# A change to a kernel

A Trainium2 kernel in Tile. Each change is traced through the code before it is run; then its result is given, and at the end why.

## The inputs

From the reference program:

~~~python
D_MODEL = 1024
BATCH = 1
SEQ = 512
DEPTH = 1
HEAD_DIM = 64
N_DIFF_HEADS = (D_MODEL // 2) // (2 * HEAD_DIM)
N_DIL_HEADS = (D_MODEL // 2) // HEAD_DIM
DIFF_WIDTH = N_DIFF_HEADS * 2 * HEAD_DIM
DIL_WIDTH = N_DIL_HEADS * HEAD_DIM
MIX_WIDTH = DIFF_WIDTH + DIL_WIDTH
D_FF = 256 * ((8 * D_MODEL // 3 + 255) // 256)
DILATED_CONFIGS = ((128, 1), (512, 4), (2048, 16))
NUM_BUCKETS = 32
MAX_DISTANCE = 2048
N_BIAS_COLS = 2 * N_DIFF_HEADS + N_DIL_HEADS
Q_BLOCK = 128
EPS = 1e-6
kernel_name = 'hybrid_diffattn_dilated_macaron'
_drawn_inputs = setup_inputs
def setup_inputs(seed: int = 0) -> dict:
    key = jax.random.key(seed)
    ks = jax.random.split(key, 20)
    f32 = jnp.float32
    nrm = lambda k, shape, scale: jax.random.normal(k, shape, f32) * scale
    gain = lambda k, shape: 1.0 + 0.05 * jax.random.normal(k, shape, f32)
    return {
        'x': jax.random.normal(ks[0], (BATCH, SEQ, D_MODEL), f32),
        'ffn1_norm': gain(ks[1], (DEPTH, D_MODEL)),
        'ffn1_w_gate': nrm(ks[2], (DEPTH, D_MODEL, D_FF), D_MODEL ** -0.5),
        'ffn1_w_up': nrm(ks[3], (DEPTH, D_MODEL, D_FF), D_MODEL ** -0.5),
        'ffn1_w_down': nrm(ks[4], (DEPTH, D_FF, D_MODEL), D_FF ** -0.5),
        'mix_norm': gain(ks[5], (DEPTH, D_MODEL)),
        'w_in': nrm(ks[6], (DEPTH, D_MODEL, 3 * MIX_WIDTH), D_MODEL ** -0.5),
        'lambda_q1': nrm(ks[7], (DEPTH, HEAD_DIM), 0.1),
        'lambda_k1': nrm(ks[8], (DEPTH, HEAD_DIM), 0.1),
        'lambda_q2': nrm(ks[9], (DEPTH, HEAD_DIM), 0.1),
        'lambda_k2': nrm(ks[10], (DEPTH, HEAD_DIM), 0.1),
        'subln_gain': gain(ks[11], (DEPTH, 2 * HEAD_DIM)),
        'w_out': nrm(ks[12], (DEPTH, MIX_WIDTH, D_MODEL), MIX_WIDTH ** -0.5),
        'ffn2_norm': gain(ks[13], (DEPTH, D_MODEL)),
        'ffn2_w_gate': nrm(ks[14], (DEPTH, D_MODEL, D_FF), D_MODEL ** -0.5),
        'ffn2_w_up': nrm(ks[15], (DEPTH, D_MODEL, D_FF), D_MODEL ** -0.5),
        'ffn2_w_down': nrm(ks[16], (DEPTH, D_FF, D_MODEL), D_FF ** -0.5),
        'rel_bias': nrm(ks[17], (NUM_BUCKETS, N_BIAS_COLS), 0.3),
        'final_norm': gain(ks[18], (D_MODEL,)),
    }
def setup_inputs(seed=0):
    import zlib
    import numpy as np
    out = dict(_drawn_inputs(seed))
    spreads = {}
    factors = {'lambda_k1': 25.056,
     'lambda_q2': 27.944,
     'lambda_k2': 42.028,
     'ffn2_norm': 3.125,
     'lambda_q1': 8.0,
     'mix_norm': 3.91}
    for name, (base, spread) in spreads.items():
        noise = np.random.default_rng([zlib.crc32(name.encode()), seed]).standard_normal(out[name].shape)
        drawn = base * np.exp(spread * noise) if base else spread * noise
        out[name] = __import__('jax').numpy.asarray(drawn.astype(out[name].dtype))
    for name, factor in factors.items():
        out[name] = (out[name] * factor).astype(out[name].dtype)
    return out
~~~

## The kernel

This version passes the check below.

~~~python
import math
from contextlib import ExitStack
import numpy as np
import concourse.bacc as _bacc
import concourse.bass as bass
import concourse.tile as _tile
from concourse import mybir
from concourse._compat import with_exitstack
from concourse.bass_utils import run_bass_kernel_spmd as _run
from concourse.masks import make_identity
F32 = mybir.dt.float32
F32R = mybir.dt.float32r
I32 = mybir.dt.int32
AF = mybir.ActivationFunctionType
ALU = mybir.AluOpType
AX = mybir.AxisListType
P = 128
S = 512
D = 1024
FF = 2816
KD = D // P
JF = FF // P
HD = 64
NQ = S // P
EPS = 1e-6
LAM0 = 0.8 - 0.6 * math.exp(-0.3 * 0)
NB = 32
MAXD = 2048
RL = 640
BIG = 1.0e30
LAM_MAX = 1.0e30
F32_MAX = 3.4028234e38
PSUM = bass.MemoryType.PSUM
DRAM = bass.MemoryType.DRAM
OFF = [0, 128, 384, 768]
@with_exitstack
def tile_macaron(ctx: ExitStack, tc, xT, wgu1, wd1, wqk, wv, wo, wgu2, wd2,
                 smalls, lams, relb, onehot, addc, out):
    nc = tc.nc
    V, A, G, T = nc.vector, nc.scalar, nc.gpsimd, nc.tensor
    cp = ctx.enter_context(tc.tile_pool(name="cp", bufs=1))
    sl = ctx.enter_context(tc.tile_pool(name="sl", bufs=1))
    wp = ctx.enter_context(tc.tile_pool(name="wp", bufs=3))
    tp = ctx.enter_context(tc.tile_pool(name="tp", bufs=2))
    sp = ctx.enter_context(tc.tile_pool(name="sp", bufs=4))
    pp = ctx.enter_context(tc.tile_pool(name="pp", bufs=4, space=PSUM))
    dp = ctx.enter_context(tc.tile_pool(name="dp", bufs=1, space=DRAM))
    def slot(i, nm, dt=F32):
        return sl.tile([P, S], dt, tag=f"slot{i}", name=nm)
    def mm_bank(nm):
        return pp.tile([P, S], F32, tag="mm", name=nm, bufs=4)
    x = [cp.tile([P, S], F32, tag=f"x{k}", name=f"x{k}") for k in range(KD)]
    xh = [cp.tile([P, S], F32R, tag=f"xh{k}", name=f"xh{k}") for k in range(KD)]
    xl = [cp.tile([P, S], F32R, tag=f"xl{k}", name=f"xl{k}") for k in range(KD)]
    sq = cp.tile([P, S], F32, tag="sq", name="sq")
    sm = cp.tile([P, 4 * KD + 1], F32, tag="sm", name="sm")
    def load_w(src, nm, n=1024):
        raw = wp.tile([P, 1024], F32, tag="raw", name=f"raw_{nm}")
        nc.sync.dma_start(raw[:, :n], src)
        h = wp.tile([P, 1024], F32R, tag="wh", name=f"wh_{nm}")
        l = wp.tile([P, 1024], F32R, tag="wl", name=f"wl_{nm}")
        return raw, h, l
    def split_w(raw, h, l, a, b):
        A.copy(h[:, a:b], raw[:, a:b])
        V.tensor_tensor(l[:, a:b], raw[:, a:b], h[:, a:b].bitcast(F32), op=ALU.subtract)
    def get_w(src, nm, n=1024):
        raw, h, l = load_w(src, nm, n)
        split_w(raw, h, l, 0, n)
        return h, l
    def mm3(po, wh, wl, mh, ml, first, last):
        T.matmul(po, wh, mh, start=first, stop=False)
        T.matmul(po, wh, ml, start=False, stop=False)
        T.matmul(po, wl, mh, start=False, stop=last)
    def split_x(k, norm):
        g = sm[:, norm * KD + k:norm * KD + k + 1]
        A.activation(xh[k][:], x[k][:], AF.Copy, scale=g)
        V.scalar_tensor_tensor(xl[k][:], x[k][:], g, xh[k][:].bitcast(F32),
                               op0=ALU.mult, op1=ALU.subtract)
    def square_x(k):
        if k == 0:
            A.activation(sq[:], x[k][:], AF.Square)
        else:
            t = tp.tile([P, S], F32, tag="ob", name=f"sqt{k}")
            A.activation(t[:], x[k][:], AF.Square)
            G.tensor_tensor(sq[:], sq[:], t[:], op=ALU.add)
    def rsqrt_small(v, n, nm):
        yi = sp.tile([P, n], I32, tag=f"yi{n}", name=f"yi_{nm}")
        V.tensor_single_scalar(yi[:], v.bitcast(I32), 1, op=ALU.logical_shift_right)
        V.tensor_scalar(yi[:], yi[:], -1.0, float(0x5F3759DF), op0=ALU.mult, op1=ALU.add)
        y = yi[:].bitcast(F32)
        t = sp.tile([P, n], F32, tag=f"yt{n}", name=f"yt_{nm}")
        for _ in range(3):
            V.scalar_tensor_tensor(t[:], y, -0.5, y, op0=ALU.mult, op1=ALU.mult)
            V.tensor_tensor(t[:], t[:], v, op=ALU.mult)
            V.scalar_tensor_tensor(y, t[:], 1.5, y, op0=ALU.add, op1=ALU.mult)
        return y
    def rstd(nm):
        ps = pp.tile([P, S], F32, tag="s", name=f"st_{nm}", bufs=2)
        for i in range(NQ):
            T.matmul(ps[:, i:i + 1], sq[:, i * P:(i + 1) * P], ones_d[:, 0:1],
                     start=True, stop=True)
        v = sp.tile([P, NQ], F32, tag="nv", name=f"nv_{nm}")
        V.tensor_scalar_add(v[:], ps[:, :NQ], EPS)
        y = rsqrt_small(v[:], NQ, nm)
        col = sp.tile([P, NQ], F32, tag="rcol", name=f"rcol_{nm}")
        V.tensor_copy(col[:], y)
        dg_ = tp.tile([P, S], F32, tag="ptb", name=f"dg_{nm}")
        dg = dg_[:].rearrange("p (i q) -> p i q", i=NQ)
        for i in range(NQ):
            V.tensor_scalar_mul(dg[:, i, :], ident[:], col[:, i:i + 1])
        pb = pp.tile([P, S], F32, tag="s", name=f"bc_{nm}", bufs=2)
        T.matmul(pb[:], ones_m[:], dg_[:], start=True, stop=True)
        bc = cp.tile([P, S], F32, tag="rbc", name=f"rbc_{nm}")
        V.tensor_copy(bc[:], pb[:])
        return bc, col
    def ffn(wgu, wd, bc_fn, nm, first=None):
        ah, al = [], []
        bc = None
        for j in range(JF):
            pg = mm_bank(f"pg{nm}{j}")
            pu = mm_bank(f"pu{nm}{j}")
            for hf in range(2):
                if j == 0 and first is not None:
                    wh, wl = first(hf)
                else:
                    wh, wl = get_w(wgu[j, hf], f"gu{nm}{j}_{hf}")
                for kk in range(4):
                    k = hf * 4 + kk
                    for c, pt in ((0, pg), (1, pu)):
                        o = kk * 256 + c * P
                        mm3(pt[:], wh[:, o:o + P], wl[:, o:o + P], xh[k][:], xl[k][:],
                            k == 0, k == KD - 1)
            if bc is None:
                bc, _ = bc_fn()
            t1 = tp.tile([P, S], F32, tag="ptb", name=f"t1{nm}{j}")
            V.tensor_tensor(t1[:], pg[:], bc[:], op=ALU.mult)
            A.activation(t1[:], t1[:], AF.Silu)
            t2 = tp.tile([P, S], F32, tag="ob", name=f"t2{nm}{j}")
            V.tensor_tensor(t2[:], pu[:], bc[:], op=ALU.mult)
            V.tensor_tensor(t2[:], t2[:], t1[:], op=ALU.mult)
            h = slot(j, f"ah{nm}{j}", F32R)
            l = slot(JF + j, f"al{nm}{j}", F32R)
            A.copy(h[:], t2[:])
            V.tensor_tensor(l[:], t2[:], h[:].bitcast(F32), op=ALU.subtract)
            ah.append(h)
            al.append(l)
        for m in range(KD):
            po = mm_bank(f"pd{nm}{m}")
            for c0 in range(0, JF, 8):
                n = min(8, JF - c0)
                wh, wl = get_w(wd[m, :, c0 * P:(c0 + n) * P], f"d{nm}{m}_{c0}", n * P)
                for kk in range(n):
                    k = c0 + kk
                    o = kk * P
                    mm3(po[:], wh[:, o:o + P], wl[:, o:o + P], ah[k][:], al[k][:],
                        k == 0, k == JF - 1)
            V.scalar_tensor_tensor(x[m][:], po[:], 0.5, x[m][:], op0=ALU.mult, op1=ALU.add)
            yield m
    nc.scalar.dma_start(sm[:], smalls)
    firsts = []
    for hf in range(2):
        raw = wp.tile([P, 1024], F32, tag="raw", name=f"raw_f{hf}")
        h = wp.tile([P, 1024], F32R, tag="wh", name=f"wh_f{hf}")
        l = wp.tile([P, 1024], F32R, tag="wl", name=f"wl_f{hf}")
        for kk in range(4):
            k = hf * 4 + kk
            nc.sync.dma_start(x[k][:], xT[k * P:(k + 1) * P, :])
            nc.sync.dma_start(raw[:, kk * 256:(kk + 1) * 256], wgu1[0, hf, :, kk * 256:(kk + 1) * 256])
            split_x(k, 0)
            split_w(raw, h, l, kk * 256, (kk + 1) * 256)
        firsts.append((h, l))
    ident = cp.tile([P, P], F32, tag="ident", name="ident")
    make_identity(nc, ident)
    ones_m = cp.tile([P, P], F32, tag="ones", name="ones_m")
    G.memset(ones_m[:], 1.0)
    ones_d = cp.tile([P, 1], F32, tag="onesd", name="ones_d")
    G.memset(ones_d[:], 1.0 / D)
    for k in range(KD):
        square_x(k)
    for m in ffn(wgu1, wd1, lambda: rstd("n1"), "a", first=lambda hf: firsts[hf]):
        split_x(m, 1)
        square_x(m)
    oh = tp.tile([P, 1280], F32, tag="pr0", name="oh")[:NB, :RL]
    nc.scalar.dma_start(oh, onehot)
    rb = sp.tile([NB, 16], F32, tag="rb", name="rb", bufs=1)
    nc.scalar.dma_start(rb[:], relb)
    ac = tp.tile([P, 1280], F32, tag="pr1", name="ac")[:16, :RL]
    nc.scalar.dma_start(ac, addc)
    bv = tp.tile([P, 1280], F32, tag="pr0", name="bv")[:16, :RL]
    for c0 in (0, 320):
        pb = pp.tile([P, S], F32, tag="s", name=f"pbias{c0}", bufs=2)
        T.matmul(pb[:16, :320], rb[:], oh[:, c0:c0 + 320], start=True, stop=True)
        V.tensor_tensor(bv[:, c0:c0 + 320], ac[:, c0:c0 + 320], pb[:16, :320], op=ALU.subtract)
    dt_ = dp.tile([16, P, RL], F32, name="bias_rows")
    nc.scalar.dma_start(dt_[:], bv.rearrange("h (o r) -> h o r", o=1).to_broadcast([16, P, RL]))
    def strip(h, i):
        b = slot(8 + i, f"strip{h}")
        ap = dt_[h, 0:1, :]
        nc.sync.dma_start(b[:], bass.AP(tensor=ap.tensor, offset=ap.offset + P - 1,
                                        ap=[[RL - 1, P], [1, S]]))
        return b
    lt = tp.tile([P, S], F32, tag="ob", name="lt")[:, :4 * HD].rearrange("p (a d) -> p a d", a=4)
    nc.scalar.dma_start(lt.rearrange("p a d -> p (a d)"), lams.to_broadcast([P, 4 * HD]))
    lp = tp.tile([P, S], F32, tag="ob", name="lp")[:, :2 * HD].rearrange("p (a d) -> p a d", a=2)
    V.tensor_tensor(lp, lt[:, 0:2, :], lt[:, 2:4, :], op=ALU.mult)
    ls = sp.tile([P, 2], F32, tag="ls", name="ls", bufs=1)
    V.reduce_sum(ls[:], lp, axis=AX.X)
    A.activation(ls[:], ls[:], AF.Exp)
    nlam = sp.tile([P, 1], F32, tag="nlam", name="nlam", bufs=1)
    V.tensor_tensor(nlam[:], ls[:, 1:2], ls[:, 0:1], op=ALU.subtract)
    V.tensor_scalar_add(nlam[:], nlam[:], -LAM0)
    keep = sp.tile([P, 1], F32, tag="keep", name="keep", bufs=1)
    V.tensor_tensor(keep[:], nlam[:], nlam[:], op=ALU.subtract)
    V.tensor_scalar(nlam[:], nlam[:], LAM_MAX, -LAM_MAX, op0=ALU.min, op1=ALU.max)
    V.tensor_tensor(nlam[:], nlam[:], keep[:], op=ALU.add)
    kap = sp.tile([P, 1], F32, tag="kap", name="kap", bufs=1)
    V.tensor_scalar_mul(kap[:], nlam[:], -1.0)
    V.tensor_tensor(kap[:], kap[:], nlam[:], op=ALU.max)
    V.tensor_scalar_max(kap[:], kap[:], 1.0)
    V.reciprocal(kap[:], kap[:])
    kap_eps = sp.tile([P, 1], F32, tag="kape", name="kap_eps", bufs=1)
    V.tensor_scalar(kap_eps[:], kap[:], EPS, kap[:], op0=ALU.mult, op1=ALU.mult)
    kap_top = sp.tile([P, 1], F32, tag="kapt", name="kap_top", bufs=1)
    V.tensor_scalar(kap_top[:], kap[:], F32_MAX, kap[:], op0=ALU.mult, op1=ALU.mult)
    sub8 = sp.tile([P, 1], F32, tag="sub8", name="sub8", bufs=1)
    V.tensor_scalar_mul(sub8[:], sm[:, 4 * KD:4 * KD + 1], 1.0 - LAM0)
    bc_m = {}
    def mix_stats():
        if not bc_m:
            bc_m["bc"], bc_m["col"] = rstd("n2")
    vt = [[None] * NQ for _ in range(2)]
    def proj_v(vi):
        ps = [mm_bank(f"pv{vi}{i}") for i in range(NQ)]
        for c in range(4):
            wh, wl = get_w(wv[vi, :, c * 1024:(c + 1) * 1024], f"v{vi}{c}")
            for kk in range(2):
                k = 2 * c + kk
                o = kk * S
                for i in range(NQ):
                    xs = slice(i * P, (i + 1) * P)
                    T.matmul(ps[i][:], xh[k][:, xs], wh[:, o:o + S], start=k == 0, stop=False)
                    T.matmul(ps[i][:], xl[k][:, xs], wh[:, o:o + S], start=False, stop=False)
                    T.matmul(ps[i][:], xh[k][:, xs], wl[:, o:o + S], start=False, stop=k == KD - 1)
        for i in range(NQ):
            v = slot(vi * 4 + i, f"v{vi}{i}")
            A.activation(v[:], ps[i][:], AF.Copy, scale=bc_m["col"][:, i:i + 1])
            vt[vi][i] = v
    qk = {}
    def proj_qk(u):
        pq = mm_bank(f"pq{u}")
        pk = mm_bank(f"pk{u}")
        for hf in range(2):
            wh, wl = get_w(wqk[u, hf], f"qk{u}{hf}")
            for kk in range(4):
                k = hf * 4 + kk
                for c, pt in ((0, pq), (1, pk)):
                    o = kk * 256 + c * P
                    mm3(pt[:], wh[:, o:o + P], wl[:, o:o + P], xh[k][:], xl[k][:],
                        k == 0, k == KD - 1)
        mix_stats()
        bc = bc_m["bc"]
        b0 = 28 + (u % 2) * 8
        tq = slot(b0, f"tq{u}")
        V.scalar_tensor_tensor(tq[:], pq[:], -(HD ** -0.5), bc[:], op0=ALU.mult, op1=ALU.mult)
        tk = slot(b0 + 1, f"tk{u}")
        V.tensor_tensor(tk[:], pk[:], bc[:], op=ALU.mult)
        q0 = slot(b0 + 2, f"q0{u}", F32R)
        q1 = slot(b0 + 3, f"q1{u}", F32R)
        k0 = slot(b0 + 4, f"k0{u}", F32R)
        k1 = slot(b0 + 5, f"k1{u}", F32R)
        kl = slot(b0 + 6, f"kl{u}", F32R)
        lo, hi = slice(0, 64), slice(64, 128)
        A.copy(q0[lo, :], tq[lo, :])
        V.tensor_tensor(q0[hi, :], tq[lo, :], q0[lo, :].bitcast(F32), op=ALU.subtract)
        A.copy(k0[lo, :], tk[lo, :])
        A.copy(k0[hi, :], tk[lo, :])
        V.tensor_tensor(kl[lo, :], tk[lo, :], k0[lo, :].bitcast(F32), op=ALU.subtract)
        A.copy(q1[hi, :], tq[hi, :])
        V.tensor_tensor(q1[lo, :], tq[hi, :], q1[hi, :].bitcast(F32), op=ALU.subtract)
        A.copy(k1[hi, :], tk[hi, :])
        A.copy(k1[lo, :], tk[hi, :])
        V.tensor_tensor(kl[hi, :], tk[hi, :], k1[hi, :].bitcast(F32), op=ALU.subtract)
        qk[u] = (q0, q1, k0, k1, kl)
    mh, ml = [], []
    def attention(u):
        q0, q1, k0, k1, kl = qk[u]
        diff = u < 4
        st = [strip(2 * u + m, (u % 2) * 2 + m) for m in range(2)]
        pr = [tp.tile([P, 1280], F32, tag=f"pr{m}", name=f"pr{u}{m}") for m in range(2)]
        mx = sp.tile([P, 2, NQ], F32, tag="mx", name=f"mx{u}")
        lsum = sp.tile([P, 2, NQ], F32, tag="lsum", name=f"ls{u}")
        for m, qs, ks, base in ((0, q0, k0, 0), (1, q1, k1, 64)):
            for i in range(NQ):
                w = (i + 1) * P
                n = max(w, 256)
                ps = pp.tile([P, S], F32, tag="s", name=f"sc{u}{m}{i}", bufs=2)
                qi = slice(i * P, (i + 1) * P)
                T.matmul(ps[:, :n], qs[:, qi], ks[:, :n], start=True, stop=False)
                T.matmul(ps[:, :n], qs[base:base + 64, qi], kl[base:base + 64, :n],
                         start=False, stop=True)
                pi = pr[m][:, OFF[i]:OFF[i] + w]
                V.tensor_tensor_reduce(out=pi, in0=ps[:, :w], in1=st[m][:, S - w:],
                                       op0=ALU.add, op1=ALU.min, scale=1.0, scalar=3.0e38,
                                       accum_out=mx[:, m, i:i + 1])
                A.activation(pi, pi, AF.Exp, scale=-1.0, bias=mx[:, m, i:i + 1],
                             accum_out=lsum[:, m, i:i + 1])
        rl = sp.tile([P, 2, NQ], F32, tag="rl", name=f"rl{u}")
        V.reciprocal(rl[:], lsum[:])
        if diff:
            cc = sp.tile([P, NQ], F32, tag="cc", name=f"cc{u}")
            V.scalar_tensor_tensor(cc[:], lsum[:, 0, :], nlam[:], rl[:, 1, :],
                                   op0=ALU.mult, op1=ALU.mult)
            cs = sp.tile([P, NQ], F32, tag="cs", name=f"cs{u}")
            V.tensor_scalar_mul(cs[:], rl[:, 0, :], kap[:])
            for i in range(NQ):
                ri = slice(OFF[i], OFF[i] + (i + 1) * P)
                V.scalar_tensor_tensor(pr[0][:, ri], pr[1][:, ri], cc[:, i:i + 1], pr[0][:, ri],
                                       op0=ALU.mult, op1=ALU.add)
        po = mm_bank(f"po{u}")
        po3 = po[:].rearrange("p (i d) -> p i d", i=NQ)
        vi = 0 if diff else 1
        fo = (u % 4) * P
        for m in range(1 if diff else 2):
            for i in range(NQ):
                w = (i + 1) * P
                pt = pp.tile([P, S], F32, tag="t", name=f"pt{u}{m}{i}", bufs=2)
                for k in range(i + 1):
                    T.transpose(pt[:, k * P:(k + 1) * P],
                                pr[m][:, OFF[i] + k * P:OFF[i] + (k + 1) * P], ident[:])
                ptb = tp.tile([P, S], F32, tag="ptb", name=f"ptb{u}{m}{i}", bufs=2)
                A.copy(ptb[:, :w], pt[:, :w])
                d0, dn = (0, P) if diff else (m * HD, HD)
                for k in range(i + 1):
                    T.matmul(po3[:, i, d0:d0 + dn], ptb[:, k * P:(k + 1) * P],
                             vt[vi][k][:, fo + d0:fo + d0 + dn], start=k == 0, stop=k == i)
        ob_ = tp.tile([P, S], F32, tag="ob", name=f"ob{u}")
        ob = ob_[:].rearrange("p (i d) -> p i d", i=NQ)
        if diff:
            ss = sp.tile([P, NQ], F32, tag="ss", name=f"ss{u}")
            for i in range(NQ):
                A.activation(ob[:, i, :], po3[:, i, :], AF.Square, scale=cs[:, i:i + 1],
                             accum_out=ss[:, i:i + 1])
            f = sp.tile([P, NQ, 1], F32, tag="f", name=f"f{u}")
            f2 = f[:].rearrange("p i o -> p (i o)")
            V.scalar_tensor_tensor(f2, ss[:], kap_top[:], cs[:], op0=ALU.is_le, op1=ALU.mult)
            V.tensor_scalar(ss[:], ss[:], 1.0 / P, kap_eps[:], op0=ALU.mult, op1=ALU.add)
            y = rsqrt_small(ss[:], NQ, f"a{u}")
            V.tensor_tensor(f2, f2, y, op=ALU.mult)
            V.tensor_tensor(ob, po3, f[:].to_broadcast([P, NQ, P]), op=ALU.mult)
        else:
            for m in range(2):
                V.tensor_tensor(ob[:, :, m * HD:(m + 1) * HD], po3[:, :, m * HD:(m + 1) * HD],
                                rl[:, m, :].rearrange("p (i o) -> p i o", o=1).to_broadcast([P, NQ, HD]),
                                op=ALU.mult)
        ot = pp.tile([P, S], F32, tag="t", name=f"ot{u}", bufs=2)
        for i in range(NQ):
            T.transpose(ot[:, i * P:(i + 1) * P], ob[:, i, :], ident[:])
        h = slot(12 + 2 * u, f"mh{u}", F32R)
        l = slot(13 + 2 * u, f"ml{u}", F32R)
        if diff:
            A.activation(h[:], ot[:], AF.Copy, scale=sub8[:])
            V.scalar_tensor_tensor(l[:], ot[:], sub8[:], h[:].bitcast(F32),
                                   op0=ALU.mult, op1=ALU.subtract)
        else:
            A.copy(h[:], ot[:])
            V.tensor_tensor(l[:], ot[:], h[:].bitcast(F32), op=ALU.subtract)
        mh.append(h)
        ml.append(l)
    proj_qk(0)
    proj_v(0)
    proj_qk(1)
    attention(0)
    proj_qk(2)
    attention(1)
    proj_v(1)
    proj_qk(3)
    attention(2)
    proj_qk(4)
    attention(3)
    proj_qk(5)
    attention(4)
    proj_qk(6)
    attention(5)
    proj_qk(7)
    attention(6)
    attention(7)
    for m in range(KD):
        po = mm_bank(f"pwo{m}")
        wh, wl = get_w(wo[m], f"wo{m}")
        for k in range(KD):
            o = k * P
            mm3(po[:], wh[:, o:o + P], wl[:, o:o + P], mh[k][:], ml[k][:], k == 0, k == KD - 1)
        V.tensor_tensor(x[m][:], po[:], x[m][:], op=ALU.add)
        split_x(m, 2)
        square_x(m)
    for m in ffn(wgu2, wd2, lambda: rstd("n3"), "b"):
        square_x(m)
    bc, _ = rstd("n4")
    for m in range(KD):
        y = tp.tile([P, S], F32, tag="ob", name=f"y{m}")
        V.scalar_tensor_tensor(y[:], x[m][:], sm[:, 3 * KD + m:3 * KD + m + 1], bc[:],
                               op0=ALU.mult, op1=ALU.mult)
        nc.sync.dma_start(out[m * P:(m + 1) * P, :], y[:])
_INS = ["xT", "wgu1", "wd1", "wqk", "wv", "wo", "wgu2", "wd2", "smalls", "lams", "relb",
        "onehot", "addc"]
_OUT_SHAPE = [D, S]
def _bucket(n):
    n = np.maximum(n, 0)
    ex = NB // 2
    nf = np.maximum(n, 1).astype(np.float32)
    large = ex + (np.log(nf / np.float32(ex)) / np.float32(math.log(MAXD / ex))
                  * np.float32(NB - ex)).astype(np.int32)
    large = np.minimum(large, NB - 1)
    return np.where(n < ex, n, large)
def _shape_constants():
    d = S - 1 - np.arange(RL)
    b = _bucket(d)
    ok = d >= 0
    onehot = ((np.arange(NB)[:, None] == b[None, :]) & ok[None, :]).astype(np.float32)
    mult = ((d <= 128) * 1 + (d % 4 == 0) * 1 + (d % 16 == 0) * 1) * ok
    addc = np.zeros((16, RL), np.float32)
    addc[:8] = np.where(ok, 0.0, BIG)
    addc[8:] = np.where(mult > 0, -np.log(np.maximum(mult, 1)), BIG)
    return onehot, addc
def kernel(x, ffn1_norm, ffn1_w_gate, ffn1_w_up, ffn1_w_down, mix_norm, w_in,
           lambda_q1, lambda_k1, lambda_q2, lambda_k2, subln_gain, w_out,
           ffn2_norm, ffn2_w_gate, ffn2_w_up, ffn2_w_down, rel_bias, final_norm):
    a = np.asarray
    def pair_tiles(l, r):
        n = l.shape[1] // P
        t = np.stack([a(l).reshape(2, 4, P, n, P), a(r).reshape(2, 4, P, n, P)], axis=0)
        return np.ascontiguousarray(t.transpose(4, 1, 3, 2, 0, 5)).reshape(n, 2, P, 1024)
    def col_tiles(w):
        k = w.shape[0] // P
        n = w.shape[1] // P
        return np.ascontiguousarray(a(w).reshape(k, P, n, P).transpose(2, 1, 0, 3)).reshape(n, P, k * P)
    wi = a(w_in[0])
    qa, ka, va, qb, kb, vb = [wi[:, i * 512:(i + 1) * 512] for i in range(6)]
    wqk = pair_tiles(np.concatenate([qa, qb], 1), np.concatenate([ka, kb], 1))
    wv = np.stack([np.ascontiguousarray(v.reshape(KD, P, S).transpose(1, 0, 2)).reshape(P, KD * S)
                   for v in (va, vb)])
    gcol = lambda g: a(g).reshape(KD, P).T
    smalls = np.concatenate([gcol(ffn1_norm), gcol(mix_norm), gcol(ffn2_norm), gcol(final_norm),
                             a(subln_gain).reshape(P, 1)], axis=1)
    lams = np.concatenate([a(lambda_q1), a(lambda_q2), a(lambda_k1), a(lambda_k2)], axis=1)
    onehot, addc = _shape_constants()
    arrays = {
        "xT": np.ascontiguousarray(a(x[0]).T),
        "wgu1": pair_tiles(a(ffn1_w_gate[0]), a(ffn1_w_up[0])),
        "wd1": col_tiles(a(ffn1_w_down[0])),
        "wqk": wqk,
        "wv": wv,
        "wo": col_tiles(a(w_out[0])),
        "wgu2": pair_tiles(a(ffn2_w_gate[0]), a(ffn2_w_up[0])),
        "wd2": col_tiles(a(ffn2_w_down[0])),
        "smalls": np.ascontiguousarray(smalls),
        "lams": np.ascontiguousarray(lams),
        "relb": a(rel_bias),
        "onehot": onehot,
        "addc": addc,
    }
    nc = _bacc.Bacc("TRN2", target_bir_lowering=False, num_devices=1)
    args = [nc.dram_tensor(n + "_dram", arrays[n].shape, mybir.dt.from_np(arrays[n].dtype),
                           kind="ExternalInput").ap() for n in _INS]
    args.append(nc.dram_tensor("out_0_dram", _OUT_SHAPE, F32, kind="ExternalOutput").ap())
    with _tile.TileContext(nc) as tc:
        tile_macaron(tc, *args)
    r = _run(nc, [{n + "_dram": arrays[n] for n in _INS}], core_ids=[0])
    return np.ascontiguousarray(r.results[0]["out_0_dram"].T).reshape(1, S, D)
~~~

## The check

Each version is built for the chip and then run in the instruction-level simulator with its race detector on. The run must end, and the outputs must be finite and agree with the reference within bounds. A version can fail by a data race, a semaphore race, a deadlock, NaN or inf, wrong values, a read of memory that it has not written, or a refusal by the build. The simulator fills memory that was never written with NaN and refuses most reads of bytes that still belong to an earlier tile. Tile gives a tile its slot at its first write; tiles of one tag take their slots in the order in which the code first writes them, while other ready work may be reordered; a deadlock over slots is found when the kernel is built. The race detector takes semaphore waits and drains, with what follows from them, as order. Queue order serves between TensorE's matmuls and transposes, except in the row-tile case below; on another engine it does not order a compute instruction's write after an earlier compute instruction's read, whatever the distance. It also counts as data races, when nothing orders them, two engines on one PSUM bank and 32-partition quadrant, reads included; two matmuls from different row tiles of one tiling mode into one bank and quadrant; and two Pool instructions in which different Q7 cores both read or both write the same 16 partitions, the cores being counted from each operand's start partition. A wait on an engine's compute instruction covers its earlier compute instructions. Most reads of SBUF or PSUM bytes last written under another tensor's name are refused, padding included.

## Change 1, to the kernel above

~~~diff
--- before.py
+++ after.py
@@ -113,7 +113,7 @@
         bc = cp.tile([P, S], F32, tag="rbc", name=f"rbc_{nm}")
         V.tensor_copy(bc[:], pb[:])
         return bc, col
-    def ffn(wgu, wd, bc_fn, nm, first=None):
+    def ffn(wgu, wd, bc_fn, nm, first=None, at={}):
         ah, al = [], []
         bc = None
         for j in range(JF):
@@ -132,6 +132,8 @@
                             k == 0, k == KD - 1)
             if bc is None:
                 bc, _ = bc_fn()
+            if j in at:
+                at[j]()
             t1 = tp.tile([P, S], F32, tag="ptb", name=f"t1{nm}{j}")
             V.tensor_tensor(t1[:], pg[:], bc[:], op=ALU.mult)
             A.activation(t1[:], t1[:], AF.Silu)
@@ -177,33 +179,36 @@
     G.memset(ones_d[:], 1.0 / D)
     for k in range(KD):
         square_x(k)
-    for m in ffn(wgu1, wd1, lambda: rstd("n1"), "a", first=lambda hf: firsts[hf]):
-        split_x(m, 1)
-        square_x(m)
-    oh = tp.tile([P, 1280], F32, tag="pr0", name="oh")[:NB, :RL]
-    nc.scalar.dma_start(oh, onehot)
-    rb = sp.tile([NB, 16], F32, tag="rb", name="rb", bufs=1)
-    nc.scalar.dma_start(rb[:], relb)
-    ac = tp.tile([P, 1280], F32, tag="pr1", name="ac")[:16, :RL]
-    nc.scalar.dma_start(ac, addc)
-    bv = tp.tile([P, 1280], F32, tag="pr0", name="bv")[:16, :RL]
-    for c0 in (0, 320):
-        pb = pp.tile([P, S], F32, tag="s", name=f"pbias{c0}", bufs=2)
-        T.matmul(pb[:16, :320], rb[:], oh[:, c0:c0 + 320], start=True, stop=True)
-        V.tensor_tensor(bv[:, c0:c0 + 320], ac[:, c0:c0 + 320], pb[:16, :320], op=ALU.subtract)
     dt_ = dp.tile([16, P, RL], F32, name="bias_rows")
-    nc.scalar.dma_start(dt_[:], bv.rearrange("h (o r) -> h o r", o=1).to_broadcast([16, P, RL]))
+    def bias_rows():
+        oh = tp.tile([P, 1280], F32, tag="pr0", name="oh")[:NB, :RL]
+        nc.scalar.dma_start(oh, onehot)
+        rb = sp.tile([NB, 16], F32, tag="rb", name="rb", bufs=1)
+        nc.scalar.dma_start(rb[:], relb)
+        ac = tp.tile([P, 1280], F32, tag="pr1", name="ac")[:16, :RL]
+        nc.scalar.dma_start(ac, addc)
+        bv = tp.tile([P, 1280], F32, tag="pr0", name="bv")[:16, :RL]
+        for c0 in (0, 320):
+            pb = pp.tile([P, S], F32, tag="s", name=f"pbias{c0}", bufs=2)
+            T.matmul(pb[:16, :320], rb[:], oh[:, c0:c0 + 320], start=True, stop=True)
+            V.tensor_tensor(bv[:, c0:c0 + 320], ac[:, c0:c0 + 320], pb[:16, :320],
+                            op=ALU.subtract)
+        nc.scalar.dma_start(dt_[:], bv.rearrange("h (o r) -> h o r", o=1).to_broadcast([16, P, RL]))
     def strip(h, i):
         b = slot(8 + i, f"strip{h}")
         ap = dt_[h, 0:1, :]
         nc.sync.dma_start(b[:], bass.AP(tensor=ap.tensor, offset=ap.offset + P - 1,
                                         ap=[[RL - 1, P], [1, S]]))
         return b
+    for m in ffn(wgu1, wd1, lambda: rstd("n1"), "a", first=lambda hf: firsts[hf],
+                 at={2: bias_rows}):
+        split_x(m, 1)
+        square_x(m)
     lt = tp.tile([P, S], F32, tag="ob", name="lt")[:, :4 * HD].rearrange("p (a d) -> p a d", a=4)
     nc.scalar.dma_start(lt.rearrange("p a d -> p (a d)"), lams.to_broadcast([P, 4 * HD]))
     lp = tp.tile([P, S], F32, tag="ob", name="lp")[:, :2 * HD].rearrange("p (a d) -> p a d", a=2)
     V.tensor_tensor(lp, lt[:, 0:2, :], lt[:, 2:4, :], op=ALU.mult)
-    ls = sp.tile([P, 2], F32, tag="ls", name="ls", bufs=1)
+    ls = sp.tile([P, 2], F32, tag="lme", name="ls", bufs=1)
     V.reduce_sum(ls[:], lp, axis=AX.X)
     A.activation(ls[:], ls[:], AF.Exp)
     nlam = sp.tile([P, 1], F32, tag="nlam", name="nlam", bufs=1)
@@ -224,175 +229,251 @@
     V.tensor_scalar(kap_top[:], kap[:], F32_MAX, kap[:], op0=ALU.mult, op1=ALU.mult)
     sub8 = sp.tile([P, 1], F32, tag="sub8", name="sub8", bufs=1)
     V.tensor_scalar_mul(sub8[:], sm[:, 4 * KD:4 * KD + 1], 1.0 - LAM0)
-    bc_m = {}
-    def mix_stats():
-        if not bc_m:
-            bc_m["bc"], bc_m["col"] = rstd("n2")
-    vt = [[None] * NQ for _ in range(2)]
-    def proj_v(vi):
-        ps = [mm_bank(f"pv{vi}{i}") for i in range(NQ)]
-        for c in range(4):
-            wh, wl = get_w(wv[vi, :, c * 1024:(c + 1) * 1024], f"v{vi}{c}")
-            for kk in range(2):
-                k = 2 * c + kk
-                o = kk * S
+    units, chunks = [], []
+    held = {}
+    def unit(src, nm):
+        units.append((src, nm))
+        return len(units) - 1
+    loaded, ready = {}, {}
+    def load(n):
+        if n < len(units) and n not in loaded:
+            loaded[n] = load_w(*units[n])
+    def prep(n):
+        if n < len(units) and n not in ready:
+            load(n)
+            raw, h, l = loaded[n]
+            split_w(raw, h, l, 0, 1024)
+            ready[n] = (h, l)
+    def ahead(n):
+        prep(n + 2)
+        load(n + 3)
+        return ready[n]
+    vt = {}
+    def v_chunks(qr):
+        vi, hf = qr // 2, qr % 2
+        us = [unit(wv[qr, c], f"v{qr}{c}") for c in range(2)]
+        st = {}
+        def chunk(c):
+            i, kh = c // 2, c % 2
+            if c == 0:
+                ahead(us[0])
+            if kh == 0:
+                st["ps"] = mm_bank(f"pv{qr}{i}")
+            po = st["ps"][:, :256]
+            wh, wl = ready[us[kh]]
+            xs = slice(i * P, (i + 1) * P)
+            for k in range(4 * kh, 4 * kh + 4):
+                o = (k % 4) * 256
+                T.matmul(po, xh[k][:, xs], wh[:, o:o + 256], start=k == 0, stop=False)
+                T.matmul(po, xl[k][:, xs], wh[:, o:o + 256], start=False, stop=False)
+                T.matmul(po, xh[k][:, xs], wl[:, o:o + 256], start=False, stop=k == KD - 1)
+            if kh == 1:
+                if hf == 0:
+                    vt[vi, i] = slot(vi * 4 + i, f"v{vi}{i}")
+                A.activation(vt[vi, i][:, hf * 256:hf * 256 + 256], po, AF.Copy,
+                             scale=held["col"][:, i:i + 1])
+            if c == 7:
+                ahead(us[1])
+        return [lambda c=c: chunk(c) for c in range(2 * NQ)]
+    qk = {}
+    lo, hi = slice(0, 64), slice(64, 128)
+    def qk_chunks(u):
+        us = [unit(wqk[u, hf], f"qk{u}{hf}") for hf in range(2)]
+        st = {}
+        def chunk(k):
+            if k == 0:
+                st["pq"] = mm_bank(f"pq{u}")
+                st["pk"] = mm_bank(f"pk{u}")
+            wh, wl = ahead(us[k // 4]) if k % 4 == 0 else ready[us[k // 4]]
+            for c, pt in ((0, st["pq"]), (1, st["pk"])):
+                o = (k % 4) * 256 + c * P
+                mm3(pt[:], wh[:, o:o + P], wl[:, o:o + P], xh[k][:], xl[k][:],
+                    k == 0, k == KD - 1)
+            if k == KD - 1:
+                finish()
+        def finish():
+            bc = held["bc"]
+            b0 = 28 + (u % 2) * 8
+            tq = slot(b0, f"tq{u}")
+            V.scalar_tensor_tensor(tq[:], st["pq"][:], -(HD ** -0.5), bc[:],
+                                   op0=ALU.mult, op1=ALU.mult)
+            tk = slot(b0 + 1, f"tk{u}")
+            V.tensor_tensor(tk[:], st["pk"][:], bc[:], op=ALU.mult)
+            q0 = slot(b0 + 2, f"q0{u}", F32R)
+            q1 = slot(b0 + 3, f"q1{u}", F32R)
+            k0 = slot(b0 + 4, f"k0{u}", F32R)
+            k1 = slot(b0 + 5, f"k1{u}", F32R)
+            kl = slot(b0 + 6, f"kl{u}", F32R)
+            A.copy(q0[lo, :], tq[lo, :])
+            A.copy(k0[lo, :], tk[lo, :])
+            V.tensor_tensor(q0[hi, :], tq[lo, :], q0[lo, :].bitcast(F32), op=ALU.subtract)
+            A.copy(k0[hi, :], tk[lo, :])
+            V.tensor_tensor(kl[lo, :], tk[lo, :], k0[lo, :].bitcast(F32), op=ALU.subtract)
+            A.copy(q1[hi, :], tq[hi, :])
+            A.copy(k1[hi, :], tk[hi, :])
+            V.tensor_tensor(q1[lo, :], tq[hi, :], q1[hi, :].bitcast(F32), op=ALU.subtract)
+            A.copy(k1[lo, :], tk[hi, :])
+            V.tensor_tensor(kl[hi, :], tk[hi, :], k1[hi, :].bitcast(F32), op=ALU.subtract)
+            qk[u] = (q0, q1, k0, k1, kl)
+        return [lambda k=k: chunk(k) for k in range(KD)]
+    mh, ml = [None] * KD, [None] * KD
+    def attention(u, s, at):
+        diff = u < 4
+        st = {}
+        def begin():
+            st["b"] = [strip(2 * u + m, (u % 2) * 2 + m) for m in range(2)]
+            st["pr"] = [tp.tile([P, 1280], F32, tag=f"pr{m}", name=f"pr{u}{m}") for m in range(2)]
+            for n in ("mx", "ls", "rl"):
+                st[n] = sp.tile([P, 2, NQ], F32, tag=n, name=f"{n}{u}")
+            for n in ("cc", "cs", "ss"):
+                st[n] = sp.tile([P, NQ], F32, tag=n, name=f"{n}{u}")
+        def score(m, i):
+            q0, q1, k0, k1, kl = qk[u]
+            qs, ks, base = ((q0, k0, 0), (q1, k1, 64))[m]
+            w = (i + 1) * P
+            n = max(w, 256)
+            ps = pp.tile([P, S], F32, tag="s", name=f"sc{u}{m}{i}", bufs=2)
+            qi = slice(i * P, (i + 1) * P)
+            T.matmul(ps[:, :n], qs[:, qi], ks[:, :n], start=True, stop=False)
+            T.matmul(ps[:, :n], qs[base:base + 64, qi], kl[base:base + 64, :n],
+                     start=False, stop=True)
+            pi = st["pr"][m][:, OFF[i]:OFF[i] + w]
+            V.tensor_tensor_reduce(out=pi, in0=ps[:, :w], in1=st["b"][m][:, S - w:],
+                                   op0=ALU.add, op1=ALU.min, scale=1.0, scalar=3.0e38,
+                                   accum_out=st["mx"][:, m, i:i + 1])
+            A.activation(pi, pi, AF.Exp, scale=-1.0, bias=st["mx"][:, m, i:i + 1],
+                         accum_out=st["ls"][:, m, i:i + 1])
+        def combine(i):
+            V.reciprocal(st["rl"][:, :, i:i + 1], st["ls"][:, :, i:i + 1])
+            if diff:
+                c = st["cc"][:, i:i + 1]
+                V.scalar_tensor_tensor(c, st["ls"][:, 0, i:i + 1], nlam[:],
+                                       st["rl"][:, 1, i:i + 1], op0=ALU.mult, op1=ALU.mult)
+                ri = slice(OFF[i], OFF[i] + (i + 1) * P)
+                p0, p1 = st["pr"]
+                V.scalar_tensor_tensor(p0[:, ri], p1[:, ri], c, p0[:, ri],
+                                       op0=ALU.mult, op1=ALU.add)
+        def turn(m, i):
+            w = (i + 1) * P
+            pt = pp.tile([P, S], F32, tag="t", name=f"pt{u}{m}{i}", bufs=2)
+            for k in range(i + 1):
+                T.transpose(pt[:, k * P:(k + 1) * P],
+                            st["pr"][m][:, OFF[i] + k * P:OFF[i] + (k + 1) * P], ident[:])
+            ptb = tp.tile([P, S], F32, tag="ptb", name=f"ptb{u}{m}{i}", bufs=2)
+            A.copy(ptb[:, :w], pt[:, :w])
+            st["ptb", m, i] = ptb
+        def values(m, i):
+            if "po" not in st:
+                st["po"] = mm_bank(f"po{u}")
+                st["po3"] = st["po"][:].rearrange("p (i d) -> p i d", i=NQ)
+            d0, dn = (0, P) if diff else (m * HD, HD)
+            fo = (u % 4) * P
+            for k in range(i + 1):
+                T.matmul(st["po3"][:, i, d0:d0 + dn], st["ptb", m, i][:, k * P:(k + 1) * P],
+                         vt[u // 4, k][:, fo + d0:fo + d0 + dn], start=k == 0, stop=k == i)
+        def norm():
+            ob_ = tp.tile([P, S], F32, tag="ob", name=f"ob{u}")
+            ob = st["ob"] = ob_[:].rearrange("p (i d) -> p i d", i=NQ)
+            po3, rl = st["po3"], st["rl"]
+            if diff:
+                cs, ss = st["cs"], st["ss"]
+                V.tensor_scalar_mul(cs[:], rl[:, 0, :], kap[:])
                 for i in range(NQ):
-                    xs = slice(i * P, (i + 1) * P)
-                    T.matmul(ps[i][:], xh[k][:, xs], wh[:, o:o + S], start=k == 0, stop=False)
-                    T.matmul(ps[i][:], xl[k][:, xs], wh[:, o:o + S], start=False, stop=False)
-                    T.matmul(ps[i][:], xh[k][:, xs], wl[:, o:o + S], start=False, stop=k == KD - 1)
+                    A.activation(ob[:, i, :], po3[:, i, :], AF.Square, scale=cs[:, i:i + 1],
+                                 accum_out=ss[:, i:i + 1])
+                f = sp.tile([P, NQ, 1], F32, tag="f", name=f"f{u}")
+                f2 = f[:].rearrange("p i o -> p (i o)")
+                V.scalar_tensor_tensor(f2, ss[:], kap_top[:], cs[:], op0=ALU.is_le, op1=ALU.mult)
+                V.tensor_scalar(ss[:], ss[:], 1.0 / P, kap_eps[:], op0=ALU.mult, op1=ALU.add)
+                y = rsqrt_small(ss[:], NQ, f"a{u}")
+                V.tensor_tensor(f2, f2, y, op=ALU.mult)
+                V.tensor_tensor(ob, po3, f[:].to_broadcast([P, NQ, P]), op=ALU.mult)
+            else:
+                for m in range(2):
+                    r = rl[:, m, :].rearrange("p (i o) -> p i o", o=1).to_broadcast([P, NQ, HD])
+                    V.tensor_tensor(ob[:, :, m * HD:(m + 1) * HD],
+                                    po3[:, :, m * HD:(m + 1) * HD], r, op=ALU.mult)
+        def finish():
+            ot = pp.tile([P, S], F32, tag="t", name=f"ot{u}", bufs=2)
+            for i in range(NQ):
+                T.transpose(ot[:, i * P:(i + 1) * P], st["ob"][:, i, :], ident[:])
+            h = mh[u] = slot(12 + 2 * u, f"mh{u}", F32R)
+            l = ml[u] = slot(13 + 2 * u, f"ml{u}", F32R)
+            if diff:
+                A.activation(h[:], ot[:], AF.Copy, scale=sub8[:])
+                V.scalar_tensor_tensor(l[:], ot[:], sub8[:], h[:].bitcast(F32),
+                                       op0=ALU.mult, op1=ALU.subtract)
+            else:
+                A.copy(h[:], ot[:])
+                V.tensor_tensor(l[:], ot[:], h[:].bitcast(F32), op=ALU.subtract)
+        def put(t, f, *a):
+            at.setdefault(t, []).append((f, a))
+        put(s - 3, begin)
+        tv = max(s + (4 if diff else 3), v_end[u])
         for i in range(NQ):
-            v = slot(vi * 4 + i, f"v{vi}{i}")
-            A.activation(v[:], ps[i][:], AF.Copy, scale=bc_m["col"][:, i:i + 1])
-            vt[vi][i] = v
-    qk = {}
-    def proj_qk(u):
-        pq = mm_bank(f"pq{u}")
-        pk = mm_bank(f"pk{u}")
-        for hf in range(2):
-            wh, wl = get_w(wqk[u, hf], f"qk{u}{hf}")
-            for kk in range(4):
-                k = hf * 4 + kk
-                for c, pt in ((0, pq), (1, pk)):
-                    o = kk * 256 + c * P
-                    mm3(pt[:], wh[:, o:o + P], wl[:, o:o + P], xh[k][:], xl[k][:],
-                        k == 0, k == KD - 1)
-        mix_stats()
-        bc = bc_m["bc"]
-        b0 = 28 + (u % 2) * 8
-        tq = slot(b0, f"tq{u}")
-        V.scalar_tensor_tensor(tq[:], pq[:], -(HD ** -0.5), bc[:], op0=ALU.mult, op1=ALU.mult)
-        tk = slot(b0 + 1, f"tk{u}")
-        V.tensor_tensor(tk[:], pk[:], bc[:], op=ALU.mult)
-        q0 = slot(b0 + 2, f"q0{u}", F32R)
-        q1 = slot(b0 + 3, f"q1{u}", F32R)
-        k0 = slot(b0 + 4, f"k0{u}", F32R)
-        k1 = slot(b0 + 5, f"k1{u}", F32R)
-        kl = slot(b0 + 6, f"kl{u}", F32R)
-        lo, hi = slice(0, 64), slice(64, 128)
-        A.copy(q0[lo, :], tq[lo, :])
-        V.tensor_tensor(q0[hi, :], tq[lo, :], q0[lo, :].bitcast(F32), op=ALU.subtract)
-        A.copy(k0[lo, :], tk[lo, :])
-        A.copy(k0[hi, :], tk[lo, :])
-        V.tensor_tensor(kl[lo, :], tk[lo, :], k0[lo, :].bitcast(F32), op=ALU.subtract)
-        A.copy(q1[hi, :], tq[hi, :])
-        V.tensor_tensor(q1[lo, :], tq[hi, :], q1[hi, :].bitcast(F32), op=ALU.subtract)
-        A.copy(k1[hi, :], tk[hi, :])
-        A.copy(k1[lo, :], tk[hi, :])
-        V.tensor_tensor(kl[hi, :], tk[hi, :], k1[hi, :].bitcast(F32), op=ALU.subtract)
-        qk[u] = (q0, q1, k0, k1, kl)
-    mh, ml = [], []
-    def attention(u):
-        q0, q1, k0, k1, kl = qk[u]
-        diff = u < 4
-        st = [strip(2 * u + m, (u % 2) * 2 + m) for m in range(2)]
-        pr = [tp.tile([P, 1280], F32, tag=f"pr{m}", name=f"pr{u}{m}") for m in range(2)]
-        mx = sp.tile([P, 2, NQ], F32, tag="mx", name=f"mx{u}")
-        lsum = sp.tile([P, 2, NQ], F32, tag="lsum", name=f"ls{u}")
-        for m, qs, ks, base in ((0, q0, k0, 0), (1, q1, k1, 64)):
-            for i in range(NQ):
-                w = (i + 1) * P
-                n = max(w, 256)
-                ps = pp.tile([P, S], F32, tag="s", name=f"sc{u}{m}{i}", bufs=2)
-                qi = slice(i * P, (i + 1) * P)
-                T.matmul(ps[:, :n], qs[:, qi], ks[:, :n], start=True, stop=False)
-                T.matmul(ps[:, :n], qs[base:base + 64, qi], kl[base:base + 64, :n],
-                         start=False, stop=True)
-                pi = pr[m][:, OFF[i]:OFF[i] + w]
-                V.tensor_tensor_reduce(out=pi, in0=ps[:, :w], in1=st[m][:, S - w:],
-                                       op0=ALU.add, op1=ALU.min, scale=1.0, scalar=3.0e38,
-                                       accum_out=mx[:, m, i:i + 1])
-                A.activation(pi, pi, AF.Exp, scale=-1.0, bias=mx[:, m, i:i + 1],
-                             accum_out=lsum[:, m, i:i + 1])
-        rl = sp.tile([P, 2, NQ], F32, tag="rl", name=f"rl{u}")
-        V.reciprocal(rl[:], lsum[:])
-        if diff:
-            cc = sp.tile([P, NQ], F32, tag="cc", name=f"cc{u}")
-            V.scalar_tensor_tensor(cc[:], lsum[:, 0, :], nlam[:], rl[:, 1, :],
-                                   op0=ALU.mult, op1=ALU.mult)
-            cs = sp.tile([P, NQ], F32, tag="cs", name=f"cs{u}")
-            V.tensor_scalar_mul(cs[:], rl[:, 0, :], kap[:])
-            for i in range(NQ):
-                ri = slice(OFF[i], OFF[i] + (i + 1) * P)
-                V.scalar_tensor_tensor(pr[0][:, ri], pr[1][:, ri], cc[:, i:i + 1], pr[0][:, ri],
-                                       op0=ALU.mult, op1=ALU.add)
-        po = mm_bank(f"po{u}")
-        po3 = po[:].rearrange("p (i d) -> p i d", i=NQ)
-        vi = 0 if diff else 1
-        fo = (u % 4) * P
-        for m in range(1 if diff else 2):
-            for i in range(NQ):
-                w = (i + 1) * P
-                pt = pp.tile([P, S], F32, tag="t", name=f"pt{u}{m}{i}", bufs=2)
-                for k in range(i + 1):
-                    T.transpose(pt[:, k * P:(k + 1) * P],
-                                pr[m][:, OFF[i] + k * P:OFF[i] + (k + 1) * P], ident[:])
-                ptb = tp.tile([P, S], F32, tag="ptb", name=f"ptb{u}{m}{i}", bufs=2)
-                A.copy(ptb[:, :w], pt[:, :w])
-                d0, dn = (0, P) if diff else (m * HD, HD)
-                for k in range(i + 1):
-                    T.matmul(po3[:, i, d0:d0 + dn], ptb[:, k * P:(k + 1) * P],
-                             vt[vi][k][:, fo + d0:fo + d0 + dn], start=k == 0, stop=k == i)
-        ob_ = tp.tile([P, S], F32, tag="ob", name=f"ob{u}")
-        ob = ob_[:].rearrange("p (i d) -> p i d", i=NQ)
-        if diff:
-            ss = sp.tile([P, NQ], F32, tag="ss", name=f"ss{u}")
-            for i in range(NQ):
-                A.activation(ob[:, i, :], po3[:, i, :], AF.Square, scale=cs[:, i:i + 1],
-                             accum_out=ss[:, i:i + 1])
-            f = sp.tile([P, NQ, 1], F32, tag="f", name=f"f{u}")
-            f2 = f[:].rearrange("p i o -> p (i o)")
-            V.scalar_tensor_tensor(f2, ss[:], kap_top[:], cs[:], op0=ALU.is_le, op1=ALU.mult)
-            V.tensor_scalar(ss[:], ss[:], 1.0 / P, kap_eps[:], op0=ALU.mult, op1=ALU.add)
-            y = rsqrt_small(ss[:], NQ, f"a{u}")
-            V.tensor_tensor(f2, f2, y, op=ALU.mult)
-            V.tensor_tensor(ob, po3, f[:].to_broadcast([P, NQ, P]), op=ALU.mult)
-        else:
             for m in range(2):
-                V.tensor_tensor(ob[:, :, m * HD:(m + 1) * HD], po3[:, :, m * HD:(m + 1) * HD],
-                                rl[:, m, :].rearrange("p (i o) -> p i o", o=1).to_broadcast([P, NQ, HD]),
-                                op=ALU.mult)
-        ot = pp.tile([P, S], F32, tag="t", name=f"ot{u}", bufs=2)
-        for i in range(NQ):
-            T.transpose(ot[:, i * P:(i + 1) * P], ob[:, i, :], ident[:])
-        h = slot(12 + 2 * u, f"mh{u}", F32R)
-        l = slot(13 + 2 * u, f"ml{u}", F32R)
-        if diff:
-            A.activation(h[:], ot[:], AF.Copy, scale=sub8[:])
-            V.scalar_tensor_tensor(l[:], ot[:], sub8[:], h[:].bitcast(F32),
-                                   op0=ALU.mult, op1=ALU.subtract)
-        else:
-            A.copy(h[:], ot[:])
-            V.tensor_tensor(l[:], ot[:], h[:].bitcast(F32), op=ALU.subtract)
-        mh.append(h)
-        ml.append(l)
-    proj_qk(0)
-    proj_v(0)
-    proj_qk(1)
-    attention(0)
-    proj_qk(2)
-    attention(1)
-    proj_v(1)
-    proj_qk(3)
-    attention(2)
-    proj_qk(4)
-    attention(3)
-    proj_qk(5)
-    attention(4)
-    proj_qk(6)
-    attention(5)
-    proj_qk(7)
-    attention(6)
-    attention(7)
-    for m in range(KD):
-        po = mm_bank(f"pwo{m}")
-        wh, wl = get_w(wo[m], f"wo{m}")
-        for k in range(KD):
+                put(s + 2 * i + m, score, m, i)
+            put(s + 2 * i + 2, combine, i)
+            if diff:
+                put(tv + 2 * i, turn, 0, i)
+                put(tv + 2 * i + 2, values, 0, i)
+            else:
+                for m in range(2):
+                    put(tv + 2 * i + m, turn, m, i)
+                    put(tv + 2 * i + m + 1, values, m, i)
+        put(tv + 9, norm)
+        put(tv + 11, finish)
+    at = {}
+    plan = ["q0", "v0", "q1", "v1", "q2", "q3", "q4", "v2", "q5", "q6", "v3", "q7"]
+    v_end = [8 * plan.index(f"v{u // 2}") + 8 for u in range(8)]
+    for w in plan:
+        chunks += (qk_chunks if w[0] == "q" else v_chunks)(int(w[1]))
+        if w[0] == "q":
+            attention(int(w[1]), len(chunks) + 2, at)
+    WO = 3
+    wo_units = [unit(wo[m], f"wo{m}") for m in range(KD)]
+    wo_ps = {}
+    def wo_mm(m, ks):
+        wh, wl = ready[wo_units[m]]
+        for k in ks:
             o = k * P
-            mm3(po[:], wh[:, o:o + P], wl[:, o:o + P], mh[k][:], ml[k][:], k == 0, k == KD - 1)
-        V.tensor_tensor(x[m][:], po[:], x[m][:], op=ALU.add)
+            mm3(wo_ps[m][:], wh[:, o:o + P], wl[:, o:o + P], mh[k][:], ml[k][:],
+                k == 0, k == KD - 1)
+    def wo_chunk(m, c):
+        if c == 0:
+            prep(wo_units[m] + 2 if m + 2 < WO else 0)
+            wo_ps[m] = mm_bank(f"pwo{m}")
+        wo_mm(m, range(2 * c, 2 * c + 2))
+    for m in range(WO):
+        chunks += [lambda m=m, c=c: wo_chunk(m, c) for c in range(3)]
+    chunks += [lambda m=m: wo_mm(m, [KD - 2]) for m in range(WO)]
+    def stats():
+        held["bc"], held["col"] = rstd("n2")
+    at.setdefault(4, []).insert(0, (stats, ()))
+    load(0)
+    load(1)
+    load(2)
+    prep(0)
+    prep(1)
+    with tc.manual_schedule(engines={mybir.EngineType.PE, mybir.EngineType.DVE,
+                                     mybir.EngineType.Activation}):
+        for t in range(max(len(chunks), max(at) + 1)):
+            if t < len(chunks):
+                chunks[t]()
+            for f, a in at.get(t, []):
+                f(*a)
+    def wo_end(m):
+        V.tensor_tensor(x[m][:], wo_ps[m][:], x[m][:], op=ALU.add)
         split_x(m, 2)
         square_x(m)
+    for m in range(WO):
+        wo_mm(m, [KD - 1])
+        wo_end(m)
+    for m in range(WO, KD):
+        prep(wo_units[m])
+        wo_ps[m] = mm_bank(f"pwo{m}")
+        wo_mm(m, range(KD))
+        wo_end(m)
     for m in ffn(wgu2, wd2, lambda: rstd("n3"), "b"):
         square_x(m)
     bc, _ = rstd("n4")
@@ -437,8 +518,8 @@
     wi = a(w_in[0])
     qa, ka, va, qb, kb, vb = [wi[:, i * 512:(i + 1) * 512] for i in range(6)]
     wqk = pair_tiles(np.concatenate([qa, qb], 1), np.concatenate([ka, kb], 1))
-    wv = np.stack([np.ascontiguousarray(v.reshape(KD, P, S).transpose(1, 0, 2)).reshape(P, KD * S)
-                   for v in (va, vb)])
+    wv = np.ascontiguousarray(np.stack([va, vb]).reshape(2, 2, 4, P, 2, 256)
+                              .transpose(0, 4, 1, 3, 2, 5)).reshape(4, 2, P, 1024)
     gcol = lambda g: a(g).reshape(KD, P).T
     smalls = np.concatenate([gcol(ffn1_norm), gcol(mix_norm), gcol(ffn2_norm), gcol(final_norm),
                              a(subln_gain).reshape(P, 1)], axis=1)
~~~

### Trace

1. The hunks, in order.
   - `ffn` gains `at={}` and calls `at[j]()` after the statistics.
   - The bias block moves into `bias_rows`, run at j=2 of the first ffn. It touches tags `pr0`, `pr1`, `rb` and PSUM tag `s`. `dt_` is created before it.
   - The lambda sums move from tag `ls` to tag `lme`.
   - Projections and attention become chunks and timed stages under `tc.manual_schedule` for PE, DVE and Activation. They touch, among others, tags `raw`/`wh`/`wl`, `mm`, `s`, `t`, `pr0`, `pr1`, `ptb`, `ob` and the slots.
   - V is projected in quarters of 256 columns, and three output tiles of `wo` start early in `mm` banks.
   - The host layout of `wv` becomes (4, 2, P, 1024).

2. `bias_rows` at j=2. `oh` and `bv` are both `pr0` with two buffers, so both fit; `ac` takes `pr1`. The `pbias` tiles use tag `s`, last used by `rstd("n1")` at j=0, whose reader `V.tensor_copy(bc[:], pb[:])` precedes. `dt_` is written by the DMA from `bv`. The first `strip` is issued only at t=7 of the schedule, and its access pattern names the same `ap.tensor`. The second ffn gets the empty dictionary. This closes.

3. Host layout. `np.stack([va, vb])` is [2, 1024, 512]; the reshape reads (vi, kh, kk, p, hf, 256) and the transpose gives (vi, hf, kh, p, kk, 256). So `wv[qr, c]` has qr = 2*vi+hf and c = kh, with columns `kk*256`. The chunk reads `o = (k % 4) * 256` from `us[kh]` for k in 4kh..4kh+3. First k=0 reads unit 0 column 0; last k=7 reads unit 1 column 768. It matches, and the output goes to columns `hf*256`.

4. Times. The plan gives q0 0-7, v0 8-15, q1 16-23, v1 24-31, q2 32-39, q3 40-47, q4 48-55, v2 56-63, q5 64-71, q6 72-79, v3 80-87, q7 88-95. Hence s = 10, 26, 42, 50, 58, 74, 82, 98. `v_end` is 16, 16, 32, 32, 64, 64, 88, 88. So tv = 16, 30, 46, 54, 64, 77, 88, 101.

5. Are values read before V exists? u=0 reads columns 0-255 of `vt[0, k]` from t=18; v0 ends at 15. u=2 reads columns 256-383 from t=48; v1 ends at 31. u=7 reads v3's half from t=102; v3 ends at 87. `held["col"]` is set at t=4, before the first scale at t=9, and `held["bc"]` before q0's `finish` at t=7. Closed.

6. Weight slots, three per tag. Units: q0 0,1; v0 2,3; q1 4,5; ... q7 22,23; wo 24-31. `ahead(n)` preps n+2 into the slot of n-1. For q, `ahead` is at k=0 and k=4, when n-1 had its last matmul one chunk earlier. For v0, units 2 and 3 are both read through chunk 7. At c=0, `ahead(2)` preps 4 in unit 1's slot, done at t=7. At c=7, after the matmuls, `ahead(3)` preps 5 in unit 2's slot, last read at c=6. Then `ahead(4)` at t=16 preps 6 in unit 3's slot, read at t=15. At the end `ahead(23)` at t=92 preps 25, and `wo_chunk(0, 0)` preps 26 at t=96, after unit 23 ended at t=95. For m=1 and 2, `prep(0)` finds `0 in ready` and does nothing. Units 24-26 hold all three slots until `wo_mm(m, [KD - 1])`; unit 27 is prepped in code after those, so nothing inside the block needs a fourth slot.

7. Could the four `mm` banks jam an in-order PE?
   - t=32-39: pq2, pk2, po1, which is three.
   - t=72: pq6, pk6 beside po4 (normed at 73), which is three; po5 comes at 78.
   - t=86: the last v3 bank is taken with po5 still open until `norm` at the same t. Even if it had to take po5's bank, that norm runs on DVE and ACT and needs only values of t=85, earlier on PE.
   - t=96, 99, 102: pwo0, pwo1, pwo2, then po7 at 102. pq7 and pk7 were read at 95 and po6 at 97, so exactly four live. `wo_mm` of k=6 at 105-107 allocates none. pwo3 comes after the block, when po7 has been read.
   No cycle forms.

8. Other two-buffer tags.
   - `pr0`/`pr1`: first written at s and s+1. u=2 at 42 needs u=0's last turn at 22; u=5 at 74 needs u=3's at 60; u=7 at 98 needs u=5's at 84.
   - `ptb`: at tv+2, `values(0, 0)` is put before `turn(0, 1)`. For u≥4, at tv+1, `values(0, 0)` precedes `turn(1, 0)`. At t=54, u=2's last values precede u=3's first turn, since u=2 was put first.
   - `t`: ot2 at 57 falls between turns at 56 and 58, and each tile is evacuated by instructions emitted with it.
   - `ob`: norm to finish spans two steps, and consecutive norms are at least eight apart.

9. Slots. Parity-0 q/k of u=2 is written at t=39, after u=0's last score at 17; u=7 at 95, after u=5's at 81. Strips reload at s-3: u=4 at 55, after u=2's scores end at 49. `mh`/`ml` take slots 12-27, apart from V's 0-7, strips 8-11 and q/k 28-42. The list is now indexed by u; `mh[5]` is set at 88 and read from t=98, `mh[6]` is set at 99 and read at 105, and `mh[7]` at 112, read after the block.

10. Stage order within a unit. `score(1, i)` is at s+2i+1, `combine(i)` at s+2i+2, turn for diff at s+4+2i or later. Each column of `rl` and `ls` is written before its read, and `norm` at tv+9 comes after `combine(3)` at s+8. For u≥4 the `cc`, `cs`, `ss` tiles are created and never written; nothing reads them, and a slot is given only at a first write.

11. Accumulation bits. In `po3` each (m, i) group runs start to stop within one `values` call, so a later start clears bits only of finished groups; the Trainium skill's page on PSUM says the clear leaves data alone. Interleaved pq, pk, V and wo groups lie in separate banks. Is there a row-tile conflict in scores? The matmuls at partition base 0 and base 64 now alternate, but into separate `s` tiles, and reuse of a tile's bank waits for the DVE reduction that read it.

12. Engines and space. The operands are the earlier kinds; scores, V and po evacuate through DVE or ACT, none through Pool. Column-sliced `reciprocal` and `scalar_tensor_tensor` stay on SBUF. Tag `ls` is freshly sized for the [P, 2, NQ] sums while `lme` takes the old one, so growth is negligible.

13. Forecast. The riskiest new access is the four-bank hold at t=102, where po7 joins pwo0-pwo2. It is closed by po6's norm at t=97 and by `wo_mm` taking no new bank inside the block. The remaining doubt is the pinned order itself, for which no backward dependence was found. The change should pass.

Verdict before the run: it passes the check (chance of passing: 83 in 100).

### Result

The version passed the check.

## Why change 1 passed

A near version deadlocked:

~~~text
DeadlockException: Deadlock detected!
Tile wh_wo3_4865 (needed by I-4867, InstTensorCopy from kernel.py::64) is waiting for a slot of tag 'wh' of pool 'wp' (bufs=3); all of that tag's slots are held by wh_wo0_4339, wh_wo1_4442, wh_wo2_4527.
Tile raw_wo6_4974 (needed by I-4975, InstDMACopy from kernel.py::59) is waiting for a slot of tag 'raw' of pool 'wp' (bufs=3); all of that tag's slots are held by raw_wo3_4863, raw_wo4_4900, raw_wo5_4937.
Tile pwo2_4735 (needed by I-4736, InstMatmult from kernel.py::71) is waiting for a slot of tag 'mm' of pool 'pp' (bufs=4); all of that tag's slots are held by po6_4632, po7_4638, pwo0_4605, pwo1_4668.
[cut]
~~~

From that version to this one (the hunks that bear on the fault; 3 others are left out):

~~~diff
--- before.py
+++ after.py
@@ -423,5 +425,5 @@
         put(tv + 11, finish)
     at = {}
-    plan = ["q0", "v0", "q1", "v1", "q2", "q3", "q4", "v2", "q5", "q6", "q7", "v3"]
+    plan = ["q0", "v0", "q1", "v1", "q2", "q3", "q4", "v2", "q5", "q6", "v3", "q7"]
     v_end = [8 * plan.index(f"v{u // 2}") + 8 for u in range(8)]
     for w in plan:
~~~

The tightest resource is tag `mm`, four banks, with PE held to code order by `manual_schedule`.

The near plan ends `"q7", "v3"`. That puts v3 at t=88-95, makes `v_end` 96 for u=6 and u=7, and gives both tv=96 through `tv = max(s + (4 if diff else 3), v_end[u])`. pwo0 opens at 96, po6 and po7 at 97, pwo1 at 99. At 102 `wo_chunk` asks for pwo2, ahead on PE of the values of u=6 and u=7 that run until 104, and their `norm` is at 105. The message names this: pwo2 waits while po6, po7, pwo0 and pwo1 hold the four slots. Its `wh` and `raw` lines are the queue behind it: wo0 to wo2 hold `wh`.

The plan `"q6", "v3", "q7"` puts v3 at 80-87 and `v_end` at 88. Then tv is 88 for u=6 and 101 for u=7. po6 is normed at 97 and po7 opens at 102, beside pwo0 to pwo2: exactly four, and no later chunk in the block takes a bank.

The rule is from the code and the message: with PE in pinned order, a request that finds every bank held can be met only if some holder's release needs nothing later on PE. A build-time deadlock gives no program, so nothing reached a chip.

The trace in hindsight. The forecast was right. Step 7 decided it, with the times of step 4: pwo0 to pwo2 and po7 are the four live banks at t=102, and po6 is normed at 97. Step 5 is false where it says "u=0 reads columns 0-255 of `vt[0, k]`": `fo = (u % 4) * P` is 0 and `dn` is P, so it reads columns 0-127. The order claim there still holds, with v0 ending at 15 and the first read at 18. Step 7 is false where it says of u=5 at t=86 that the norm "runs on DVE and ACT": u=5 takes the `else` branch, two `V.tensor_tensor` calls on DVE alone, and the conclusion stands. In step 6, "both read through chunk 7" is wrong for unit 2, which is last read at c=6, as the same step says later. Steps 7 and 13 rest on a guess about `manual_schedule`, whose code is not printed; the near message agrees with pinned order, and the pass settles the doubt for this plan in the build and simulator.

To carry over. When a hand-pinned schedule overlaps stages that draw on one bank tag, compute each holder's open and release times from the plan and check that no request comes, in engine order, before the work that frees a full set of holders.
